# A change to a kernel

A Trainium2 kernel in raw Bass. Each change is traced through the code before it is run; then its result is given, and at the end why.

## The inputs

From the reference program:

~~~python
D_MODEL = 1024
BATCH = 1
SEQ = 512
DEPTH = 2
DEC_BATCH = 8
DEC_SEQ = 8
PAST_LEN = 2048
PAGE_SIZE = 128
N_MIXERS = 2
N_MLA_LAYERS = (DEPTH + N_MIXERS - 1) // N_MIXERS
N_SSM_LAYERS = DEPTH // N_MIXERS
N_HEADS = 16
D_NOPE = 64
D_ROPE = 32
D_V = 64
Q_LORA = 512
KV_LORA = 256
ROPE_THETA = 10000.0
Q_BLOCK = 128
D_IN_MLA = Q_LORA + KV_LORA + D_ROPE
GROUP_SIZE = 16
N_GROUPS = D_MODEL // GROUP_SIZE
STATE_DIM = 64
DT_MIN = 1e-3
DT_MAX = 1e-1
D_FF = 4 * D_MODEL
EPS = 1e-6
kernel_name = "hybrid_mla_s5_decoder_step"
~~~

The reference program's inputs, by name, type and shape:

~~~text
x_prompt: float32 [1, 512, 1024]
x_sample: float32 [8, 8, 1024]
cache_ckv: float32 [1, 160, 128, 256]
cache_kpe: float32 [1, 160, 128, 32]
state_ssm_re: float32 [1, 8, 64, 64]
state_ssm_im: float32 [1, 8, 64, 64]
page_table: int32 [8, 16]
norm_mix: float32 [2, 1024]
norm_mlp: float32 [2, 1024]
norm_final: float32 [1024]
mla_w_in: float32 [1, 1024, 800]
mla_q_norm: float32 [1, 512]
mla_kv_norm: float32 [1, 256]
mla_w_q_up: float32 [1, 512, 1536]
mla_w_kv_up: float32 [1, 256, 2048]
mla_w_o: float32 [1, 1024, 1024]
ssm_a_re: float32 [1, 64, 64]
ssm_a_im: float32 [1, 64, 64]
ssm_log_dt: float32 [1, 64]
ssm_b_re: float32 [1, 64, 64, 16]
ssm_b_im: float32 [1, 64, 64, 16]
ssm_c_re: float32 [1, 64, 16, 64]
ssm_c_im: float32 [1, 64, 16, 64]
ssm_d: float32 [1, 1024]
ssm_w_glu: float32 [1, 1024, 2048]
mlp_w1: float32 [2, 1024, 4096]
mlp_w2: float32 [2, 4096, 1024]
~~~

## The kernel

This version passes the check below. Parts that the changes do not touch are left out, as marked.

~~~python
from contextlib import ExitStack
import math
import concourse.bass as bass
from concourse import mybir
from concourse.alu_op_type import AluOpType as ALU
F32 = mybir.dt.float32
F32R = mybir.dt.float32r
BF16 = mybir.dt.bfloat16
I32 = mybir.dt.int32
ACT = mybir.ActivationFunctionType
AX = mybir.AxisListType
ds = bass.ds
P = 128
D = 1024
KT = D // P
SEQ, DEC_B, DEC_Q = 512, 8, 8
NS = DEC_B * DEC_Q
N = SEQ + NS
HALF = N // 2
HEADS, NOPE, ROPE, DV = 16, 64, 32, 64
QL_D, KV_D = 512, 256
HD = NOPE + ROPE
SCALE = HD ** -0.5
PAIRS = HEADS // 2
BLK = SEQ // P
PAGES, PAGE = 16, 128
PAST = PAGES * PAGE
FF = 4 * D
# ... lines 29 to 33 left out
NC = N // T
PC = SEQ // T
# ... lines 36 to 41 left out
FRONT = 3
RAW = 4
CUT = 2
HI, LO = 0, 1
PASSES = ((HI, (HI, LO)), (LO, (HI,)))
# ... lines 47 to 52 stand in the diff
        self.sem, self.n, self.i, self.stride, self.k = sem, 0, None, 0, 0
    def add(self, k=1):
        if self.i is None:
            self.n += k
        else:
            self.k += k
    def now(self, back=0):
        if self.i is None:
            return self.n - back
        return self.i * self.stride + (self.n + self.k - back)
    def enter(self, i, stride):
        self.i, self.stride, self.k = i, stride, 0
# ... lines 65 to 68 left out
def build(nc, I, O):
    ctx = ExitStack()
    with ctx:
        def sb(name, shape, dt=F32):
            return ctx.enter_context(nc.sbuf_tensor(name, shape, dt))
        def sem(name):
            return ctx.enter_context(nc.semaphore(name))
# ... lines 76 to 79 left out
        arena, zR = sb_with_parts("arena", [P, 18432], [P, FF // P // 2, 2, N], F32R)
        side, hR = sb_with_parts("side", [P, 2 * KT * N], [P, KT, 2, N], F32R)
        xT = sb("xT", [P, KT, N])
        hT = sb("hT", [P, KT, N])
# ... lines 84 to 88 left out
        ropeq = sb("ropeq", [P, N])
        ropek = sb("ropek", [P, N])
# ... lines 91 to 95 left out
        sq = sb("sq", [P, 2, N])
        kpR = sb("kpR", [P, N])
        acc = sb("acc", [P, N])
        rstd = sb("rstd", [P, N])
        tmpa = sb("tmpa", [P, 2, N])
        same = sb("same", [P, GS])
        a8 = sb("a8", [P, 5, GP])
        stat = sb("stat", [P, 36])
# ... lines 104 to 140 left out
        SW = PAST + DEC_Q
# ... lines 142 to 146 left out
        kpT3 = cut_view(3 * 256).rearrange("p (a n) -> p a n", a=3)
        S = view(2 * SW).rearrange("p (a n) -> p a n", a=2)
# ... lines 149 to 200 left out
        bank01 = ctx.enter_context(nc.psum_tensor("bank01", [P, 2, 512], F32))
        bank23 = ctx.enter_context(nc.psum_tensor("bank23", [P, 2, 512], F32))
        bank45 = ctx.enter_context(nc.psum_tensor("bank45", [P, 2, 512], F32))
        bank67 = ctx.enter_context(nc.psum_tensor("bank67", [P, 2, 512], F32))
        bank6, bank7 = bank67[:, 0, :], bank67[:, 1, :]
# ... lines 206 to 226 left out
        h_hi = sem("h_hi")
        h_lo_v = sem("h_lo_v")
# ... lines 229 to 259 left out
        ct_done, ct_hi, ct_sb, kt_a, kt_v = sem("ct_done"), sem("ct_hi"), sem("ct_sb"), sem("kt_a"), sem("kt_v")
        sc_done, sc_sb, dm_ready, d_exp = sem("sc_done"), sem("sc_sb"), sem("dm_ready"), sem("d_exp")
        dt_done, dt_a, dt_v, ov_done, ol_sb, olt_done, olt_sb = (
            sem("dt_done"), sem("dt_a"), sem("dt_v"), sem("ov_done"), sem("ol_sb"), sem("olt_done"), sem("olt_sb"))
        wkvf_in, os_done, os_sb = sem("wkvf_in"), sem("os_done"), sem("os_sb")
# ... lines 265 to 283 left out
        B_MLP = [B_B + 8, B_B + 8 + 64 + 16]
# ... lines 285 to 288 left out
        T_MLP = [T_B + 8, T_B + 8 + 48 + 16]
        T_GLU = T_MLP[0] + 48
        T_OUT = T_MLP[1] + 48
        R_A, R_B, R_MLP, R_GLU, R_END = 0, 8, [16, 32], 24, 40
# ... lines 293 to 340 left out
        def _(sp):
# ... lines 342 to 351 left out
            for half in range(2):
                cols = slice(half * (D // 2), (half + 1) * (D // 2))
# ... lines 354 to 411 left out
            def first_pages(p):
                for j in range(2):
                    g = p * 2 + j
                    dst = pages[:, 0, g, :] if isinstance(g, int) else\
# ... lines 416 to 476 left out
            sp.wait_ge(quarter_used, 4 * (DEC_B - 1))
            sp.dma_start(wkvf[:, :, :], w_kvup).then_inc(wkvf_in, 16)
            sp.wait_ge(kp3_sb, DEC_B)
# ... lines 480 to 482 left out
            def load_mlp(i):
                for half in range(2):
                    n0 = B_MLP[i] + 32 * half
# ... lines 486 to 496 left out
                    if (i, half) == (0, 1):
                        for it in range(4):
                            load_down(it)
                            if it == 1:
                                sp.wait_ge(blk_done, n0)
# ... lines 502 to 533 left out
            for j in (0, 1, BLK):
                sp.wait_ge(fin_y, {0: 1, 1: 2, BLK: 3}[j])
                dst = O["y_prompt"][0, j * P:(j + 1) * P, :] if j < BLK else O["y_sample"].rearrange("b q n -> (b q) n")
                rows = P if j < BLK else NS
                sp.dma_start(dst, ynat[0:rows, j, :]).then_inc(y_out, 16)
            sp.wait_ge(y_out, 16 * (BLK + 1))
        @block.gpsimd
        def _(pool):
# ... lines 542 to 548 left out
            def rest_of_weights(p):
# ... lines 550 to 552 left out
                for h in range(2):
                    for to, at, n in ((0, 0, HD), (96, 80, 16), (112, 64, 16)):
                        pool.tensor_tensor(wqL[:, :, h, to:to + n], wq_raw[h][:, :, at:at + n],
                                           wqH[:, :, h, to:to + n].bitcast(F32), ALU.subtract).then_inc(wq_lo, 1)
# ... lines 557 to 566 left out
            pool.tensor_tensor(bb[:, 0], tw(0), tw(1), ALU.subtract).then_inc(bb_made, 1)
            pool.tensor_tensor(bb[:, 1], tw(2), tw(3), ALU.add).then_inc(bb_made, 1)
# ... lines 569 to 571 left out
            def chunk_of_pair(p, last=False):
# ... lines 573 to 590 left out
                pool.tensor_tensor(Y[:, 0].rearrange("p q n -> p (q n)"), t[0], t[1], ALU.subtract).then_inc(y_made, 1)
                pool.tensor_tensor(Y[:, 1].rearrange("p q n -> p (q n)"), t[2], t[3], ALU.add).then_inc(y_made, 1)
# ... lines 593 to 601 left out
                pool.tensor_tensor(CA[:, 0].rearrange("p q k o -> p (q k o)"), t[0], t[1], ALU.add).then_inc(ca_made, 1)
                pool.tensor_tensor(CA[:, 1].rearrange("p q k o -> p (q k o)"), t[2], t[3], ALU.subtract).then_inc(ca_made, 1)
# ... lines 604 to 642 left out
            def rest_of_hidden(i):
                for half in range(2):
                    z0 = 32 * i + 16 * half
                    with pool.Fori(0, 8) as it:
                        for s in range(2):
# ... lines 648 to 650 left out
                            pool.tensor_tensor(part_of(zR, m, LO), hid[:, s, :], part_of(zR, m, HI).bitcast(F32),
                                               ALU.subtract).then_inc(z_lo, 1)
# ... lines 653 to 674 left out
        def _(pe):
# ... lines 676 to 694 left out
            def first_block():
# ... lines 696 to 699 left out
                for k in range(KT):
                    pe.wait_ge(h_hi, R_A + k + 1)
# ... lines 702 to 717 left out
            def tokens_to_rows(c0, done):
# ... lines 719 to 721 left out
                pe.matmul(bank45[:, 1, 0:NS], stat[:, c0 + BLK:c0 + BLK + 1].to_broadcast([P, P]), ident[:, 0:NS],
                          start=True, stop=True).then_inc(done, 1)
# ... lines 724 to 734 left out
            def block_mm(n, bank, tokens, first, last, s=None, new=None):
# ... lines 736 to 750 left out
                else:
                    for j, (k, wp, xp) in enumerate(steps):
                        if wp == HI and xp == HI:
                            pe.wait_ge(h_hi, new + k + 1)
# ... lines 755 to 848 left out
            def query_product(p, h, banks):
                pe.wait_ge(wq_lo, p * 6 + 6)
                for a in range(2):
                    cols = slice(a * HALF, (a + 1) * HALF)
# ... lines 853 to 946 left out
            def turn_pages(b, par, g):
# ... lines 948 to 953 left out
                pe.wait_ge([kt_a, kt_v][g % 2], b * 4 + g // 2)
                turn_rotary(b, g)
                ins = turn_latents(b, par, g)
                ins.then_inc(ct_done, 1)
            def turn_rotary(b, g):
                for j in range(2):
                    ins = transpose([bank23[:, 1, :], bank7][g % 2][0:3 * ROPE, j * P:(j + 1) * P],
                                    KP3[:, 2 * g + j, :, :].rearrange("p z n -> p (z n)").bitcast(F32))
                return ins
            def turn_latents(b, par, g):
                for j in range(2):
                    for r in range(2):
                        ins = transpose(bank01[:, g % 2, r * 256 + j * P:r * 256 + (j + 1) * P],
                                        pages[:, par, 2 * g + j, r * P:(r + 1) * P])
                return ins
            def turn_new(k):
# ... lines 970 to 972 left out
                cols = slice(SEQ, N) if k == 0 else slice((k - 1) * P, k * P)
                rows = NS if k == 0 else P
                for r in range(2):
                    transpose(bank[0:rows, r * P:(r + 1) * P], ckvT[:, r, cols])
                transpose(bank[0:rows, 256:256 + ROPE], kpR[64:96, cols]).then_inc(nat_done, 1)
            def group_scores(b, par, g):
                n = DEC_Q if g == 8 else 256
                bank = bank45[:, g % 2, 0:n]
                if g < 8:
                    pe.wait_ge(ct_sb, b * 8 + (g + 1))
                    pe.wait_ge([kt_a, kt_v][g % 2], b * 4 + (g // 2 + 1))
                pe.wait_ge(sc_sb, b * 9 + (g - 1 if g >= 2 else 0) + CREDIT)
                new = b * DEC_Q
                cols = slice(new, new + DEC_Q) if isinstance(b, int) else ds(new, DEC_Q)
                first = True
                for wp, parts in PASSES:
                    for xp in parts:
                        for r in range(2):
                            rhs = cT[g % 3][:, xp, r, :] if g < 8 else ckvN[:, xp, r, cols]
                            pe.matmul(bank, QLb[:, par, wp, r, :], rhs, start=first, stop=False)
                            first = False
                rhs = kpT3[0:3 * ROPE, g % 3, :] if g < 8 else kpeN3[0:3 * ROPE, cols]
                ins = pe.matmul(bank, QP3[0:3 * ROPE, par, :], rhs, start=False, stop=(g < 8))
                if g == 8:
                    ins = pe.matmul(bank, ident[:, :], nmask[:, :], start=False, stop=True)
# ... lines 998 to 1006 stand in the diff
                        c0 = (4 * j + t) * P
                        ins = transpose(bank6[:, t * P:(t + 1) * P], S[:, par, c0:c0 + P])
                else:
                    ins = transpose(bank6[0:DEC_Q, 0:P], S[:, par, PAST:PAST + DEC_Q])
# ... lines 1011 to 1030 left out
            def phase(now, old=None, following=None):
# ... lines 1032 to 1034 left out
                for g in range(9):
# ... lines 1036 to 1038 left out
                    if old is None and g <= BLK:
                        turn_new(g)
                    if old is not None:
                        if g in (1, 2, 3, 5):
                            turn_probs(*old, {1: 0, 2: 1, 3: 2, 5: 3}[g])
                        if g in (2, 4, 6):
                            quarter_values(*old, {2: 0, 4: 1, 6: 2}[g])
                        if g == 6:
                            turn_probs(*old, 4)
                        if g == 7:
                            quarter_values(*old, 3)
                            new_values(old[0])
                    if following is not None and g == 7:
                        turn_pages(*following, 0)
                if old is not None:
                    turn_output(old[0])
# ... lines 1055 to 1066 left out
            turn_rotary(0, 0).then_inc(ct_done, 1)
# ... lines 1068 to 1070 left out
            turn_rotary(0, 1).then_inc(ct_done, 1)
# ... lines 1072 to 1081 left out
            pe.wait_ge(olt_sb, DEC_B + CREDIT)
# ... lines 1083 to 1093 left out
            def mlp(i):
                for half in range(2):
                    n0, t0, z0 = B_MLP[i] + 32 * half, T_MLP[i] + 24 * half, 32 * i + 16 * half
# ... lines 1097 to 1101 left out
                    n0, t0 = n0 + 16, t0 + 16
# ... lines 1103 to 1121 left out
            def tokens_down(t):
# ... lines 1123 to 1127 left out
                transpose([bank6, bank7][t % 2][0:NS, 0:P], gained[:, t % 2, SEQ:N]).then_inc(fin_t, 1)
# ... lines 1129 to 1225 left out
        def _(act):
            for s in (sig_ready, o_sb, p_exp, sc_sb, dt_a, yt_sb):
                act.sem_inc(s, CREDIT)
            def copy(out, in_, scale=1.0):
                return act.activation(out, in_, ACT.Copy, scale=scale)
# ... lines 1231 to 1233 left out
            def cut_scaled(m, v):
                act.activation(hR[:, m, HI, :], xT[:, m, :], ACT.Identity, scale=vecs[:, v + m:v + m + 1])\
                    .then_inc(h_hi, 1)
# ... lines 1237 to 1250 left out
            act.activation(nat[0:GP, 2, 2:4], nat[0:GP, 2, 0:2], ACT.Exp).then_inc(aprep, 1)
            act.wait_ge(dprep, 1)
            act.activation(nat[0:GP, 25, :], nat[0:GP, 23, :], ACT.Exp)
# ... lines 1254 to 1256 left out
            copy(vecs[:, :], bank45[:, 1, 0:VROWS]).then_inc(head_sb, 1)
            act.wait_ge(head_done, 2)
            copy(xT[:, :, SEQ:N], bank45[:, 0, :].rearrange("p (k n) -> p k n", k=KT)).then_inc(head_sb, 1)
            act.wait_ge(head_sb, 1)
            act.wait_ge(head_sb, 2)
            def square_tokens(t):
                rows = P if t < BLK else NS
                act.activation(xnat[0:rows, t, :], xnat[0:rows, t, :], ACT.Square,
                               accum_out=stat[0:rows, t:t + 1]).then_inc(ssx_ready, 1)
            def c_turned(a):
                act.wait_ge(c_done, a + 1)
                for half in range(2):
                    ins = copy(Cp[64 * half:64 * half + 64, a, :, :].rearrange("p (b q) o -> p b q o", b=2),
# ... lines 1270 to 1272 left out
            def cut_block(n, raw=None, place=None):
                raw = n % RAW if raw is None else raw
                place = n % CUT if place is None else place
# ... lines 1276 to 1279 left out
                act.activation(wR[:, place, HI, :, :], wraw[:, raw, :, :], ACT.Copy).then_inc(w_hi, 1)
            def cut_queries_of(p):
                act.wait_ge(wq_in, p * 32 + 32)
                if not (isinstance(p, int) and p == 0):
                    act.wait_ge(q_done, p * 2)
                for h in range(2):
# ... lines 1286 to 1294 stand in the diff
                copy(xT[:, k, 0:SEQ], bank67[:, k % 2, :]).then_inc(tile_free, 1)
                act.wait_ge(tile_free, k + 1)
                cut_scaled(k, V_MIX)
                if k == 2:
                    cut_block(0)
# ... lines 1300 to 1303 left out
            for m in range(6):
# ... lines 1305 to 1314 left out
                if m < 2:
                    copy(halves(ckvT[:, m, :]), src).then_inc(tile_free, 1)
# ... lines 1317 to 1321 left out
                if m == 2:
                    act.wait_ge(r0_stat, 2)
                    act.activation(stat[:, BLK + 1:2 * BLK + 2], stat[:, BLK + 1:2 * BLK + 2], ACT.Sqrt).then_inc(r0_root, 1)
                    act.wait_ge(const_in, 16 * 5)
                    act.wait_ge(head_in, 16 * 7)
                    copy(ident16[:, :], ident[:, :]).then_inc(mask_cut, 1)
                    copy(cmask16[:, :], cmask[:, :]).then_inc(mask_cut, 1)
                if m == 4:
                    cut_queries_of(0)
                if m == 5:
                    act.wait_ge(pw_done, 1)
                    copy(PW[:, 0:16, :].rearrange("p a q -> p (a q)"), bank45[:, 0, :])
                    copy(a8[:, 2:5, :].rearrange("p a q -> p (a q)"), bank45[:, 1, 4 * GP:7 * GP])
                    copy(PW[:, 16:20, :].rearrange("p a q -> p (a q)"), bank45[:, 1, 0:4 * GP]).then_inc(pw_sb, 1)
# ... lines 1336 to 1338 left out
            def unit_exp(p, u):
                n = (UNITS[u][1] + 1) * P
                act.wait_ge(nm_ready, p * 8 + (u + 1))
                act.activation(score_banks[u % 3][:, 0:n], score_banks[u % 3][:, 0:n], ACT.Exp,
                               bias=stat[:, u % 3:u % 3 + 1],
                               accum_out=stat[:, 3 + u % 3:4 + u % 3]).then_inc(p_exp, 1)
# ... lines 1345 to 1350 left out
            def heads_out(p):
                act.wait_ge(pv_done, p * 8 + 8 + CREDIT)
                copy(hT[:, ds(p, 1), 0:SEQ].rearrange("p o n -> p (o n)"), bank45[:, 0, :]).then_inc(o_sb, 2)
# ... lines 1354 to 1359 left out
            def chunk_inputs(p):
                act.wait_ge(kd_done, p + CREDIT)
                for half in range(2):
                    rows = slice(64 * half, 64 * half + 64)
                    copy(bbD[rows, :, :, GS * half:GS * half + GS], bb[rows, :, ds(p * QC, QC), :]).then_inc(bbD_sb, 1)
            def cut_keys(b, par):
# ... lines 1366 to 1369 left out
                if not (isinstance(b, int) and b == 0):
                    act.wait_ge(ct_done, b * 8)
                copy(KP3[:, :, 0:2, :], KP[:, par, :, :].unsqueeze(2).to_broadcast([P, PAGES, 2, ROPE])).then_inc(kp3_hi, 1)
            def cut_queries(b, par):
                cols = slice(b * P, (b + 1) * P) if isinstance(b, int) else ds(b * P, P)
                copy(QP3[0:ROPE, par, :], QPE[0:ROPE, cols])
                copy(QP3[2 * ROPE:3 * ROPE, par, :], QPE[0:ROPE, cols])
                copy(QLb[:, par, HI, :, :], QL[:, :, cols]).then_inc(qh_ready, 1)
# ... lines 1378 to 1384 left out
            def tokens_out(k):
# ... lines 1386 to 1389 left out
                copy(kpeNat[0:rows, (k - 1) % (BLK + 1), :], bank[0:rows, KV_D:KV_D + ROPE]).then_inc(nat_sb, 1)
            def keys_out(p, par):
                act.wait_ge(k_done, p + 1)
                for h in range(2):
                    copy(kT[par][0:NOPE, h, :], bank6[64 * h:64 * h + 64, :]).then_inc(k_sb, 1)
            def up_keys_out(p, bank):
                act.wait_ge(uk_done, p + 1 + CREDIT)
                copy(ukT[0:NOPE, :, :].rearrange("p a n -> p (a n)"), bank[0:NOPE, :]).then_inc(uk_sb, 1)
# ... lines 1398 to 1438 left out
            def pages_turned(b, par, g):
                act.wait_ge(ct_done, b * 8 + (g + 1))
                if not (isinstance(b, int) and b == 0 and g < 3):
                    act.wait_ge(sc_done, ring_free(b, g))
                copy(cT[g % 3][:, HI, :, :].rearrange("p r n -> p (r n)"), bank01[:, g % 2, :]).then_inc(ct_hi, 1)
                if g % 2 == 0:
                    copy(kpT3[0:3 * ROPE, g % 3, :], bank23[0:3 * ROPE, 1, 0:256]).then_inc(kt_a, 1)
            def score_copy(b, par, g):
                if g == 0:
                    act.wait_ge(dt_done, b * 5 - 5 + CREDIT if not isinstance(b, int) else
                                max(b - 1, 0) * 5 + CREDIT)
                n = DEC_Q if g == 8 else 256
# ... lines 1451 to 1466 stand in the diff
                        if g == 6:
                            cut_queries(*following)
                        if g == 7:
# ... lines 1470 to 1479 stand in the diff
                act.wait_ge(dt_done, b * 5 + (j + 1) + CREDIT)
                if j < 4:
                    copy(PT[:, 4 * j:4 * j + 4, :].rearrange("p g n -> p (g n)"), bank6[:, :]).then_inc(dt_a, 1)
                else:
                    copy(PTN[0:DEC_Q, :], bank6[0:DEC_Q, 0:P]).then_inc(dt_a, 1)
            pages_turned(0, 0, 0)
            heads_out(PAIRS - 1)
            pages_turned(0, 0, 1)
            phase((0, 0), None, (1, 1))
            cut_block(B_B)
            with act.Fori(0, DEC_B // 2 - 1) as i:
# ... lines 1491 to 1501 stand in the diff
                    act.wait_ge(tile_free, t0)
                    with act.Fori(0, 4) as it:
                        for s in range(4):
                            n = it * 4 + (n0 + s)
                            cut_block(n + 1, (n0 + s + 1) % RAW, (n0 + s + 1) % CUT)
# ... lines 1507 to 1511 left out
                            act.activation(part_of(zR, it * 4 + s, HI), hid[:, s % 2, :], ACT.Copy).then_inc(z_hi, 1)
                    n0, t0 = n0 + 16, t0 + 16
# ... lines 1514 to 1518 left out
                    def down(it):
                        for j in range(2):
                            for c in range(2):
                                n = it * 4 + (n0 + 2 * j + c)
                                if isinstance(n, int) and n + 1 == B_END:
                                    continue
                                cut_block(n + 1, (n0 + 2 * j + c + 1) % RAW, (n0 + 2 * j + c + 1) % CUT)
# ... lines 1526 to 1549 left out
                    else:
                        with act.Fori(0, 4) as it:
                            down(it)
            def tokens_down(t):
                act.wait_ge(fin_t, t + 1)
# ... lines 1555 to 1561 stand in the diff
                cut_scaled(m, V_MLP)
                act.wait_ge(sq_used, Q_MLP0 + m - 1)
                act.activation(sq[:, m % 2, :], xT[:, m, :], ACT.Square).then_inc(sq_ready, 1)
            mlp(0)
            act.wait_ge(var_ready, 3)
            act.activation(rstd[:, 0:NC], rstd[:, 0:NC], ACT.Sqrt).then_inc(rstd_ready, 1)
            def decay_of(g):
# ... lines 1569 to 1571 left out
                copy(decay[g % 2][:, 0:q1 - q0, :, 1:SEG],
                     a8[:, 4, q0:q1].unsqueeze(2).unsqueeze(2).to_broadcast([P, q1 - q0, 2, SEG - 1])).then_inc(decay_sb, 1)
            act.wait_ge(h0_done, 1)
            copy(Z[:, :, :, PC:NC].rearrange("p q a b -> p a b q"),
                 bank6[:, :].rearrange("p (a b q) -> p a b q", a=2, b=DEC_B)).then_inc(h0_sb, 1)
            decay_of(0)
            decay_of(1)
            for k in range(KT):
                act.wait_ge(xs_done, k + 1)
                src = pair[k % 2][:, :, 0:4 * NC].rearrange("p h (z c) -> p h z c", c=NC)
                for s in range(SEGS):
                    copy(X[:, s, 4 * k:4 * k + 4].rearrange("p (h q) a j -> p h (q a) j", h=2), src[:, :, :, SEG * s:SEG * s + SEG])
                copy(XF[:, 4 * k:4 * k + 4].rearrange("p (h q) a b -> p h (q a) b", h=2), src[:, :, :, PC:NC]).then_inc(xs_sb, 1)
            def chunk_outputs(k):
# ... lines 1586 to 1588 left out
                for half in range(2):
                    ins = copy(ystage[k % 2][0:NC, :, :].rearrange("p t (q a o) -> p a q t o", a=2, o=GS)[:, half],
# ... lines 1591 to 1594 left out
            for k in range(KT):
# ... lines 1596 to 1600 left out
                act.activation(halves(hT[:, k, :]), bank45[:, :, 0:HALF], ACT.Gelu_apprx_tanh).then_inc(g_sb, 1)
            act.wait_ge(f_done, 1)
            copy(fstage[:, 0:512], bank7[:, :]).then_inc(f_sb, 1)
            copy(fstage[0:GP, 512:512 + 2 * P], bank6[0:GP, 0:2 * P]).then_inc(f_sb, 1)
            act.wait_ge(yc_done, KT)
            cut_tokens(zR[:, KT:, :, :], g_sb, 0)
# ... lines 1607 to 1618 left out
            act.activation(stat[:, 35:36], ones[:, 0:1], ACT.Sqrt)
# ... lines 1620 to 1623 left out
            act.activation(stat[:, 0:BLK], stat[:, 0:BLK], ACT.Sqrt)
            act.activation(stat[0:NS, BLK:BLK + 1], stat[0:NS, BLK:BLK + 1], ACT.Sqrt).then_inc(rstd_ready, 1)
            act.wait_ge(rstd_ready, 4)
            act.wait_ge(fin_sb, KT)
            for j in (2, 3):
                act.activation(ynat[:, j, :], ynat[:, j, :], ACT.Copy, scale=stat[:, j:j + 1]).then_inc(fin_ya, 1)
# ... lines 1630 to 1633 left out
        def _(dve):
            for s in (ql_sb, olt_sb, z_ready, p_sb, kd_sb, dt_v):
                dve.sem_inc(s, CREDIT)
            step = Tally(dstep)
            def own(ins):
                step.add()
                return ins.then_inc(dstep, 1)
            def settle():
                dve.wait_ge(dstep, step.now())
# ... lines 1643 to 1646 left out
            def add_square(n, place):
                dve.wait_ge(sq_ready, n + 1)
                dve.wait_ge(sq_used, n)
                tt(acc[:, :], acc[:, :], sq[:, place, :], ALU.add).then_inc(sq_used, 1)
            def inverse(n):
                dve.wait_ge(ss_done, n + 1)
                own(dve.tensor_scalar(halves(rstd[:, :]), bank45[:, :, 0:HALF], 1.0 / D, EPS, ALU.mult, ALU.add))
# ... lines 1654 to 1661 stand in the diff
                dve.wait_ge(h_hi, n0 + k + 1)
                dve.scalar_tensor_tensor(out=hR[:, k, LO, :], in0=xT[:, k, :], scalar=vecs[:, v + k:v + k + 1],
                                         in1=hR[:, k, HI, :].bitcast(F32), op0=ALU.mult, op1=ALU.subtract)\
                    .then_inc(h_lo_v, 1)
            def cut_rest(n, raw=None, place=None):
                raw = n % RAW if raw is None else raw
                place = n % CUT if place is None else place
                dve.wait_ge(w_hi, n + 1)
                tt(wR[:, place, LO, :, :], wraw[:, raw, :, :], wR[:, place, HI, :, :].bitcast(F32), ALU.subtract)\
                    .then_inc(w_lo, 1)
            def rest_of_latent(r):
                dve.wait_ge(cq_hi, r + 1)
                dve.wait_ge(w_lo, (4, 5, 7, 7)[r])
                for a in range(2):
                    ins = dve.scalar_tensor_tensor(out=cq_lo[r][a], in0=in_banks[(r + 2) % 3][:, a, 0:HALF],
                                                   scalar=vecs[:, V_Q + r:V_Q + r + 1],
                                                   in1=cqH[:, r, a * HALF:(a + 1) * HALF].bitcast(F32),
                                                   op0=ALU.mult, op1=ALU.subtract)
                ins.then_inc(tile_free, 1)
            dve.memset(stat[:, 0:BLK + 1], 0.0).then_inc(r0_stat, 1)
# ... lines 1682 to 1691 left out
            own(dve.tensor_scalar(t1, th, 1.0 / (2 * math.pi), magic, ALU.mult, ALU.add))
            settle()
            own(dve.tensor_scalar(t1, t1, -magic, None, ALU.add))
            settle()
            c1, c2 = 6.28125, 2029.0 / 2 ** 20
            for part in (c1, c2, 2 * math.pi - c1 - c2):
                own(dve.scalar_tensor_tensor(out=th, in0=t1, scalar=-part, in1=th, op0=ALU.mult, op1=ALU.add))
# ... lines 1699 to 1743 left out
            tt(kpR[:, :], sq[:, 0, :], sq[:, 1, :], ALU.add).then_inc(sq_used, 2)
            dve.wait_ge(ssx_ready, BLK + 1)
            r0 = stat[:, BLK + 1:2 * BLK + 2]
            own(dve.tensor_scalar(r0, stat[:, 0:BLK + 1], 1.0 / D, EPS, ALU.mult, ALU.add))
            settle()
            dve.reciprocal(r0, r0).then_inc(r0_stat, 1)
# ... lines 1750 to 1766 left out
            dve.tensor_scalar(v0e[:, SEQ:N], bank45[:, 1, 0:NS], EPS / D, EPS * EPS, ALU.mult, ALU.add).then_inc(rows_sb, 1)
# ... lines 1768 to 1776 left out
            tt(ropek[64:128, SEQ:N], ropek[64:128, SEQ:N], bank45[64:128, 1, 0:NS], ALU.mult).then_inc(rows_sb, 1)
            powers(4)
            dve.tensor_copy(t1, pi(8)).then_inc(powers_ready, 1)
            def latent_rstd(n, width):
# ... lines 1781 to 1784 left out
                dve.reciprocal(rstd[:, :], rstd[:, :]).then_inc(var_ready, 1)
# ... lines 1786 to 1839 left out
            def queries_out(p, par, h, banks):
                dve.wait_ge(q_done, p * 2 + (h + 1))
                tt(halves(qT[par][:, h, :]), banks[:, :, 0:HALF], halves(ropeq[:, :]), ALU.mult).then_inc(qn_sb, 1)
                tt(swapped_part[:, h, :], banks[96:128, 1, HALF - NS:HALF], ropeq[96:128, SEQ:N], ALU.mult).then_inc(qn_sb, 1)
            def rotary_rows(p, par):
                dve.wait_ge(qn_sb, p * 4 + 4)
                for h in range(2):
                    tt(QPE[0:ROPE, :].rearrange("p (t h) -> p t h", h=HEADS)[:, :, ds(p * 2 + h, 1)],
                       qT[par][64:96, h, SEQ:N].unsqueeze(2), swapped_part[:, h, :].unsqueeze(2), ALU.add).then_inc(ql_sb, 1)
# ... lines 1849 to 1854 left out
            def values_out(p):
                dve.wait_ge(v_done, p + 1)
                dve.wait_ge(pv_done, p * 8 + CREDIT)
                dve.tensor_copy(V[:, :, :].rearrange("p t n -> p (t n)"), bank7[:, :]).then_inc(v_sb, 1)
            def lags_out(p):
                dve.wait_ge(kd_done, p + 1 + CREDIT)
                dve.wait_ge(kd_out, p * (16 * T) + CREDIT)
                dve.scalar_tensor_tensor(out=kdc[:, P:P + GS], in0=same[:, :], scalar=vecs[:, ds(p + V_D, 1)],
                                         in1=bank7[:, 0:GS], op0=ALU.mult, op1=ALU.add)
                dve.tensor_copy(kdc[:, P + GS:2 * P], bank7[:, GS:P]).then_inc(kd_sb, 1)
# ... lines 1865 to 1898 left out
            with dve.Fori(0, PAIRS // 2 - 1) as i:
                step.enter(i, 2 * 8)
                pair_of_heads(i * 2 + 1, 1)
                pair_of_heads(i * 2 + 2, 0)
                step.leave(PAIRS // 2 - 1)
            pair_of_heads(PAIRS - 1, 1, last=True)
            def rest_of_keys(b, par):
                dve.wait_ge(kp3_hi, b + 1)
                tt(KP3[:, :, 2, :], KP[:, par, :, :], KP3[:, :, 0, :].bitcast(F32), ALU.subtract).then_inc(kp3_sb, 1)
            def rest_of_queries(b, par):
                dve.wait_ge(qh_ready, b + 1)
                cols = slice(b * P, (b + 1) * P) if isinstance(b, int) else ds(b * P, P)
# ... lines 1911 to 1921 stand in the diff
                own(dve.tensor_reduce(stat[:, 6 + 9 * par + g:7 + 9 * par + g], S[:, par, g * 256:g * 256 + n],
                                      AX.X, ALU.max))
                if g == 8:
                    settle()
                    dve.tensor_reduce(stat[:, 24 + par:25 + par], stat[:, 6 + 9 * par:15 + 9 * par], AX.X, ALU.max,
                                      negate=True).then_inc(dm_ready, 1)
            def probs_out(b, j):
                if j == 1:
                    dve.wait_ge(ov_done, b + CREDIT)
# ... lines 1931 to 1938 stand in the diff
                dve.tensor_scalar(OLn[:, :], bank23[:, 0, 0:256], stat[:, 28 + par:29 + par], None, ALU.mult)\
                    .then_inc(ol_sb, 1)
            def latent_turned(b):
                dve.wait_ge(olt_done, b + 1 + CREDIT)
                out = OLT[:, :, b, :] if isinstance(b, int) else OLT[:, :, ds(b, 1), :].rearrange("p r o n -> p r (o n)")
                dve.tensor_copy(out, bank6[:, 0:256].rearrange("p (r n) -> p r n", r=2)).then_inc(olt_sb, 1)
            def phase(now, old=None, following=None):
                for g in range(9):
# ... lines 1947 to 1949 left out
                    if old is not None:
                        if g in (2, 5):
                            probs_out(old[0], {2: 1, 5: 3}[g])
                        if g == 7:
                            latent_out(*old)
                    if following is not None:
# ... lines 1956 to 1961 left out
                if old is not None:
                    latent_turned(old[0])
                if following is not None:
                    rest_of_pages(*following, 1)
            dve.wait_ge(new_hi, 1)
            tt(ckvN[:, LO, :, :], ckvT[:, :, SEQ:N], ckvN[:, HI, :, :].bitcast(F32), ALU.subtract).then_inc(new_sb, 1)
            tt(kpeN3[2 * ROPE:3 * ROPE, :], kpR[64:96, SEQ:N], kpeN3[2 * ROPE:3 * ROPE, :].bitcast(F32), ALU.subtract)\
                .then_inc(new_sb, 1)
            rest_of_queries(0, 0)
            rest_of_keys(0, 0)
            rest_of_pages(0, 0, 0)
            lags_out(PAIRS - 1)
            rest_of_pages(0, 0, 1)
# ... lines 1975 to 1987 stand in the diff
                x = row(xT, m)
                tt(halves(x), halves(x), pair[j][:, :, 0:HALF], ALU.add).then_inc(tile_free, 1)
            def residual_scaled(m, j, k):
                x = row(xT, m)
                tt(halves(scaled), pair[j][:, :, 0:HALF], halves(rstd[:, :]), ALU.mult).then_inc(part_add, 1)
                dve.wait_ge(part_add, k + 1)
                tt(x, x, scaled, ALU.add).then_inc(tile_free, 1)
            temps = tmpa.rearrange("p a n -> p (a n)")
            def square_turn(n):
# ... lines 1997 to 2005 left out
                own(tt(c2, tv[0], tv[1], ALU.subtract))
                settle()
            def more_turns(n, lo, count):
# ... lines 2009 to 2015 left out
                own(tt(R[:, 0, :, n + lo:n + lo + count], tv[0], tv[1], ALU.subtract))
                own(tt(R[:, 1, :, n + lo:n + lo + count], tv[2], tv[3], ALU.add))
# ... lines 2018 to 2041 left out
            def mlp(i):
                for half in range(2):
                    n0, t0, z0 = B_MLP[i] + 32 * half, T_MLP[i] + 24 * half, 32 * i + 16 * half
                    with dve.Fori(0, 4) as it:
                        for s in range(4):
                            n = it * 4 + (n0 + s)
                            cut_rest(n + 1, (n0 + s + 1) % RAW, (n0 + s + 1) % CUT)
# ... lines 2049 to 2051 left out
                    n0, t0 = n0 + 16, t0 + 16
# ... lines 2053 to 2057 left out
                    def down(it):
                        for j in range(2):
                            for c in range(2):
                                n = it * 4 + (n0 + 2 * j + c)
                                if isinstance(n, int) and n + 1 == B_END:
                                    continue
                                cut_rest(n + 1, (n0 + 2 * j + c + 1) % RAW, (n0 + 2 * j + c + 1) % CUT)
                                if (i, half) == (0, 1):
                                    if it == j == c == 0:
                                        dve.wait_ge(blk_done, n0)
                                    state_turns(it * 4 + 2 * j + c)
                            dve.wait_ge(blk_done, it * 4 + (n0 + 2 * j + 2))
# ... lines 2070 to 2074 left out
                            down(it)
                    else:
                        final = (i, half) == (1, 1)
                        with dve.Fori(0, 4 - final) as it:
                            down(it)
# ... lines 2080 to 2086 stand in the diff
                residual(m, (T_B + m) % 2)
                rest_scaled(R_MLP[0], m, V_MLP)
                add_square(Q_MLP0 + m, m % 2)
            mlp(0)
            dve.wait_ge(ss_done, 4)
            own(dve.tensor_scalar(rstd[:, 0:NC], bank45[:, 0, 0:NC], 1.0 / D, EPS, ALU.mult, ALU.add))
            settle()
            dve.reciprocal(rstd[:, 0:NC], rstd[:, 0:NC]).then_inc(var_ready, 1)
# ... lines 2095 to 2106 left out
            def group_states(g):
                t0, t1 = TILES_OF[g]
                qs, qn = slice(4 * t0, 4 * t1), 4 * (t1 - t0)
# ... lines 2110 to 2124 left out
                own(tt(x(0), tv[0], tv[1], ALU.subtract))
                own(tt(x(1), tv[2], tv[3], ALU.add))
# ... lines 2127 to 2150 left out
                tt(Z[:, qs, 1, SEG + 1:PC], last(tv[2]), last(tv[3]), ALU.subtract).then_inc(z_state, 1)
# ... lines 2152 to 2179 left out
            for m in range(KT):
# ... lines 2181 to 2188 left out
                tt(x, x, g.rearrange("p (s c) -> p s c", s=T), ALU.add).then_inc(x_new, 1)
# ... lines 2190 to 2197 left out
            dve.reciprocal(stat[0:NS, BLK:BLK + 1], stat[0:NS, BLK:BLK + 1]).then_inc(var_ready, 1)
            dve.wait_ge(rstd_ready, 4)
            dve.wait_ge(fin_sb, KT)
            for j in (0, 1):
                dve.tensor_scalar(ynat[:, j, :], ynat[:, j, :], stat[:, j:j + 1], None, ALU.mult).then_inc(fin_y, 1)
# ... lines 2203 to 2215 left out
    half = ROPE // 2
# ... lines 2217 to 2244 left out
~~~

## The check

Each version is built for the chip and then run in the instruction-level simulator with its race detector on. The run must end, and the outputs must be finite and agree with the reference within bounds. A version can fail by a data race, a semaphore race, a deadlock, NaN or inf, wrong values, a read of memory that it has not written, or a refusal by the build. The simulator fills memory that was never written with NaN and refuses most reads of bytes that still belong to an earlier tile. The race detector takes semaphore waits and drains, with what follows from them, as order. Queue order serves between TensorE's matmuls and transposes, except in the row-tile case below; on another engine it does not order a compute instruction's write after an earlier compute instruction's read, whatever the distance. It also counts as data races, when nothing orders them, two engines on one PSUM bank and 32-partition quadrant, reads included; two matmuls from different row tiles of one tiling mode into one bank and quadrant; and two Pool instructions in which different Q7 cores both read or both write the same 16 partitions, the cores being counted from each operand's start partition. A wait on an engine's compute instruction covers its earlier compute instructions. Most reads of SBUF or PSUM bytes last written under another tensor's name are refused, padding included.

## Change 1, to the kernel above

~~~diff
--- before.py
+++ after.py
@@ -47,6 +47,7 @@
 V_MIX, V_MLP, V_FIN, V_Q, V_KV, V_D = 0, 16, 32, 40, 44, 46
 VROWS = 54
 AHEAD = 2
+OPEN_SLOTS = 3
 CREDIT = 1
 class Tally:
     def __init__(self, sem):
@@ -998,9 +999,11 @@
                 ins.then_inc(sc_done, 1)
             def turn_probs(b, par, j):
                 if j == 0:
-                    pe.wait_ge(d_exp, b + 1)
+                    pe.wait_ge(d_exp, b * 2 + 1)
                     pe.wait_ge(olt_sb, b + CREDIT)
                 else:
+                    if j == 2:
+                        pe.wait_ge(d_exp, b * 2 + 2)
                     probs_turned(b, j - 1)
                 if j < 4:
                     for t in range(4):
@@ -1286,9 +1289,9 @@
                     for to, at, n in ((0, 0, HD), (96, 80, 16), (112, 64, 16)):
                         ins = act.activation(wqH[:, :, h, to:to + n], wq_raw[h][:, :, at:at + n], ACT.Copy)
                 ins.then_inc(wq_hi, 1)
-            def cut_tokens(dst, ready, r0):
-                for k in range(KT):
-                    act.wait_ge(ready, r0 + k + 1 if r0 is not None else 1)
+            def cut_tokens(dst, ready, r0, done=0):
+                for k in range(done, KT):
+                    act.wait_ge(ready, r0 + k + 1 if r0 is not None else done + 1)
                     act.activation(dst[:, k, HI, :], hT[:, k, :], ACT.Copy).then_inc(h_hi, 1)
             for k in range(KT):
                 act.wait_ge(tile_done, k + 1)
@@ -1451,16 +1454,19 @@
                 act.wait_ge(sc_done, b * 9 + (g + 1) + CREDIT)
                 copy(S[:, par, g * 256:g * 256 + n], bank45[:, g % 2, 0:n]).then_inc(sc_sb, 1)
             def phase(now, old=None, following=None):
-                if old is not None:
-                    softmax(*old)
                 for g in range(9):
                     if g + 2 < 8:
                         pages_turned(*now, g + 2)
+                    if old is not None and g == 0:
+                        softmax(*old, 0)
+                    if old is not None and g == 1:
+                        probs_out(old[0], 0)
+                        softmax(*old, 1)
                     score_copy(*now, g)
                     if old is None and g <= BLK:
                         tokens_out(g)
-                    if old is not None and g in (1, 3, 6):
-                        probs_out(old[0], {1: 0, 3: 2, 6: 4}[g])
+                    if old is not None and g in (3, 6):
+                        probs_out(old[0], {3: 2, 6: 4}[g])
                     if following is not None:
                         if g == 5:
                             cut_keys(*following)
@@ -1470,10 +1476,12 @@
                             pages_turned(*following, 0)
                 if following is not None:
                     pages_turned(*following, 1)
-            def softmax(b, par):
+            def softmax(b, par, half):
                 act.wait_ge(dm_ready, b + 1)
-                act.activation(S[:, par, :], S[:, par, :], ACT.Exp, bias=stat[:, 24 + par:25 + par],
-                               accum_out=stat[:, 26 + par:27 + par]).then_inc(d_exp, 1)
+                cols = slice(half * (PAST // 2), SW if half else PAST // 2)
+                total = 26 + par + 4 * half
+                act.activation(S[:, par, cols], S[:, par, cols], ACT.Exp, bias=stat[:, 24 + par:25 + par],
+                               accum_out=stat[:, total:total + 1]).then_inc(d_exp, 1)
             def probs_out(b, j):
                 if j == 0:
                     act.wait_ge(ov_done, b + CREDIT)
@@ -1491,11 +1499,18 @@
                 phase((i * 2 + 1, 1), (i * 2, 0), (i * 2 + 2, 0))
                 phase((i * 2 + 2, 0), (i * 2 + 1, 1), (i * 2 + 3, 1))
             phase((DEC_B - 1, 1), (DEC_B - 2, 0))
-            softmax(DEC_B - 1, 1)
-            for j in (0, 2, 4):
-                probs_out(DEC_B - 1, j)
+            softmax(DEC_B - 1, 1, 0)
+            probs_out(DEC_B - 1, 0)
+            softmax(DEC_B - 1, 1, 1)
+            probs_out(DEC_B - 1, 2)
+            for k in range(OPEN_SLOTS):
+                act.activation(zR[:, k, HI, 0:SEQ], hT[:, k, 0:SEQ], ACT.Copy).then_inc(os_sb, 1)
+            probs_out(DEC_B - 1, 4)
             act.wait_ge(os_done, 1)
-            copy(hT[:, :, SEQ:N], bank01[:, 0, :].rearrange("p (k n) -> p k n", k=KT)).then_inc(os_sb, 1)
+            samples_out = bank01[:, 0, :].rearrange("p (k n) -> p k n", k=KT)
+            for k in range(OPEN_SLOTS):
+                act.activation(zR[:, k, HI, SEQ:N], samples_out[:, k, :], ACT.Copy).then_inc(h_hi, 1)
+            copy(hT[:, OPEN_SLOTS:KT, SEQ:N], samples_out[:, OPEN_SLOTS:KT, :]).then_inc(os_sb, 1)
             def mlp(i):
                 for half in range(2):
                     n0, t0, z0 = B_MLP[i] + 32 * half, T_MLP[i] + 24 * half, 32 * i + 16 * half
@@ -1555,7 +1570,7 @@
                 copy(ynat[:, 0:BLK, t * P:(t + 1) * P], bank45[:, t % 2, :].rearrange("p (t n) -> p t n", t=BLK))
                 copy(ynat[0:NS, BLK, t * P:(t + 1) * P], [bank6, bank7][t % 2][0:NS, 0:P]).then_inc(fin_sb, 1)
             act.wait_ge(out_sem, 16 * 5)
-            cut_tokens(zR, os_sb, None)
+            cut_tokens(zR, os_sb, None, OPEN_SLOTS)
             for m in range(KT):
                 cut_block(B_B + m + 1)
                 act.wait_ge(tile_free, T_B + m + 1)
@@ -1654,8 +1669,8 @@
                 settle()
                 own(dve.reciprocal(rstd[:, :], rstd[:, :]))
                 settle()
-            def rest_of(n0, dst):
-                for k in range(KT):
+            def rest_of(n0, dst, done=0):
+                for k in range(done, KT):
                     dve.wait_ge(h_hi, n0 + k + 1)
                     tt(dst[:, k, LO, :], hT[:, k, :], dst[:, k, HI, :].bitcast(F32), ALU.subtract).then_inc(h_lo_v, 1)
             def rest_scaled(n0, k, v):
@@ -1911,11 +1926,12 @@
                 tt(QP3[ROPE:2 * ROPE, par, :], QPE[0:ROPE, cols], QP3[0:ROPE, par, :].bitcast(F32), ALU.subtract)\
                     .then_inc(qp_ready, 1)
             def rest_of_pages(b, par, g):
+                if g % 2 == 1:
+                    dve.wait_ge(ct_done, b * 8 + (g + 1))
+                    dve.tensor_copy(kpT3[0:3 * ROPE, g % 3, :], bank7[0:3 * ROPE, 0:256]).then_inc(kt_v, 1)
                 dve.wait_ge(ct_hi, b * 8 + (g + 1))
                 tt(cT[g % 3][:, LO, :, :].rearrange("p r n -> p (r n)"), bank01[:, g % 2, :],
                    cT[g % 3][:, HI, :, :].rearrange("p r n -> p (r n)").bitcast(F32), ALU.subtract).then_inc(ct_sb, 1)
-                if g % 2 == 1:
-                    dve.tensor_copy(kpT3[0:3 * ROPE, g % 3, :], bank7[0:3 * ROPE, 0:256]).then_inc(kt_v, 1)
             def group_max(b, par, g):
                 n = DEC_Q if g == 8 else 256
                 dve.wait_ge(sc_sb, b * 9 + (g + 1) + CREDIT)
@@ -1931,8 +1947,10 @@
                 dve.wait_ge(dt_done, b * 5 + (j + 1) + CREDIT)
                 dve.tensor_copy(PT[:, 4 * j:4 * j + 4, :].rearrange("p g n -> p (g n)"), bank6[:, :]).then_inc(dt_v, 1)
             def latent_out(b, par):
-                dve.wait_ge(d_exp, b + 1)
-                own(dve.reciprocal(stat[:, 28 + par:29 + par], stat[:, 26 + par:27 + par]))
+                dve.wait_ge(d_exp, b * 2 + 2)
+                own(tt(stat[:, 28 + par:29 + par], stat[:, 26 + par:27 + par], stat[:, 30 + par:31 + par], ALU.add))
+                settle()
+                own(dve.reciprocal(stat[:, 28 + par:29 + par], stat[:, 28 + par:29 + par]))
                 settle()
                 dve.wait_ge(ov_done, b + 1 + CREDIT)
                 dve.wait_ge(olt_done, b + CREDIT)
@@ -1975,13 +1993,16 @@
             phase((0, 0), None, (1, 1))
             cut_rest(B_B)
             with dve.Fori(0, DEC_B // 2 - 1) as i:
-                step.enter(i, 2 * (9 + 1))
+                step.enter(i, 2 * (9 + 2))
                 phase((i * 2 + 1, 1), (i * 2, 0), (i * 2 + 2, 0))
                 phase((i * 2 + 2, 0), (i * 2 + 1, 1), (i * 2 + 3, 1))
                 step.leave(DEC_B // 2 - 1)
             phase((DEC_B - 1, 1), (DEC_B - 2, 0))
             for j in (1, 3):
                 probs_out(DEC_B - 1, j)
+            for k in range(OPEN_SLOTS):
+                dve.wait_ge(os_sb, k + 1)
+                tt(zR[:, k, LO, 0:SEQ], hT[:, k, 0:SEQ], zR[:, k, HI, 0:SEQ].bitcast(F32), ALU.subtract)
             latent_out(DEC_B - 1, 1)
             latent_turned(DEC_B - 1)
             def residual(m, j):
@@ -2080,7 +2101,12 @@
                         if final:
                             down(3)
             clear_acc()
-            rest_of(R_B, zR)
+            samples_out = bank01[:, 0, :].rearrange("p (k n) -> p k n", k=KT)
+            for k in range(OPEN_SLOTS):
+                dve.wait_ge(h_hi, R_B + k + 1)
+                tt(zR[:, k, LO, SEQ:N], samples_out[:, k, :], zR[:, k, HI, SEQ:N].bitcast(F32), ALU.subtract)\
+                    .then_inc(h_lo_v, 1)
+            rest_of(R_B, zR, OPEN_SLOTS)
             for m in range(KT):
                 cut_rest(B_B + m + 1)
                 dve.wait_ge(blk_done, B_B + m + 1)
~~~

### Trace

1. The diff, hunk by hunk.
- H1: new constant `OPEN_SLOTS = 3`.
- H2 (PE `turn_probs`): `d_exp` waits become `2b+1` at j=0 and `2b+2` at j=2.
- H3 (ACT `cut_tokens`): `done` offset; with `r0=None` the wait becomes `done+1`.
- H4 (ACT `phase`): softmax halves at g=0 and g=1; `probs_out(.,0)` moves before `score_copy(1)`.
- H5 (`softmax`): columns 0:1024 and 1024:2056 of `S`; sums into `stat` 26+par and 30+par.
- H6 (ACT tail): early writes of `zR[:,0:3,HI,0:SEQ]` counted on `os_sb`; three reads of `bank01[:,0]` counted on `h_hi`; `hT` copy for k=3..7 only.
- H7: `cut_tokens(zR, os_sb, None, 3)`.
- H8 (DVE `rest_of`): `done` offset.
- H9 (`rest_of_pages`): the `kpT3` copy from `bank7` moves first and waits on `ct_done`.
- H10 (`latent_out`): waits `2b+2`, adds the two sums, one more `own`.
- H11: tally stride 22; DVE writes `zR[:,0:3,LO,0:SEQ]` after `os_sb`.
- H12: DVE reads `bank01[:,0]` for k=0..2 after `h_hi`; `rest_of(R_B, zR, 3)`.

2. `d_exp` counts. Batch b now adds two increments, both from ACT: b=0 gives 1, 2; b=3 gives 7, 8; b=7 gives 15, 16. `turn_probs` j=0 reads columns 0:512 and j=1 512:1024, both inside half 0, covered by `2b+1`. j=2 reads 1024:1536, j=3 1536:2048, j=4 2048:2056, all behind `2b+2`. Every transposed column has its exponential first.

3. Is there a cycle in the new phase order? ACT at g=1 runs `pages_turned(3)`, then `probs_out(old,0)`, which waits `dt_done >= 5b+1+CREDIT`. PE at g=1 reaches `turn_probs(old,0)` after the unprinted lines 1036 to 1038. If these hold `group_scores(now,1)`, its wait is `sc_sb >= 9b+CREDIT`, which does not need `score_copy(1)`. `turn_probs(old,0)` needs `d_exp = 2b+1`, issued at ACT g=0. `pages_turned(3)` stood before `probs_out` in the old order too. `turn_probs(.,2)` at PE g=3 needs half 1, issued at ACT g=1. The printed waits form no cycle.

4. The sums. `total` is 26, 27 for half 0 and 30, 31 for half 1, inside `stat[P,36]`. The printed users are 0..9, 6..25, 28, 29 and 35; uses on unprinted lines cannot be seen. DVE adds 26+par and 30+par after `2b+2`, settles, inverts in place, settles. Rewrite by batch b+2: its softmax waits `dm_ready >= b+3`, which DVE raises at g=8 of phase b+2, after `latent_out(b)` at g=7 of phase b+1. That chain orders the read before the overwrite.

5. Tally. A phase with `old` has 9 `own` calls from `group_max` and now 2 from `latent_out`: 11, twice per trip, 22. The stride agrees.

6. H9. The `bank7` read waits `ct_done >= 8b+g+1`, which is the increment on the last latent transpose, issued after `turn_rotary`; TensorE order covers the rotary transposes. PE rewrites `bank7` only after `kt_v >= 4b+g//2`, unchanged. ACT does not read `bank7` here. The write side is weaker: `kpT3[g%3]` was last read by `group_scores(g-3)`, and the old `ct_hi` wait carried ACT's `sc_done >= ring_free(b,g)`. Now the order must come from DVE's earlier `group_max` wait on `sc_sb` or from PE order through `ct_done`. If `turn_pages(g)` is issued after `group_scores(g-3)`, the wait on the later PE instruction covers it; `turn_pages(following,0)` at g=7 fits that pattern. The deciding lines (1036 to 1038, 1947 to 1949, 1956 to 1961) are left out.

7. H9 and `bank01[:,g%2]`. PE's next write to that bank must follow DVE's subtract, which is now issued after the `kt_v` increment. `group_scores` waits `ct_sb >= 8b+g+1`, and the waits in lines 948 to 953 are not printed. This remains undecided by the printed lines.

8. `os_sb` counts. ACT gives 1, 2, 3 for the early copies and 4 for the `hT` copy. DVE waits 1, 2, 3 for k=0, 1, 2; `cut_tokens` waits `done+1 = 4`. All increments come from one engine. `h_hi` gets R_B+1..R_B+3 (9, 10, 11) from the PSUM copies and 12..16 from `cut_tokens`; the total of 8 is unchanged, as is that of `h_lo_v`.

9. Early `zR` writes. `zR` shares `arena` with the views of the decode stage. Slot k is 2×576 floats, so three slots cover floats 0..3455. They are written while `PT`, `PTN` and `S` of batch 7 are still live. Most of the layout of the views (lines 104 to 140, 142 to 146 and 149 to 200) is left out, so an overlap is neither shown nor excluded. `hT[:,k,0:SEQ]` comes from `heads_out`, an ACT write, followed by many waited-on ACT increments. The `LO` prompt writes on DVE carry no increment, but the later `h_lo_v` increment on DVE covers them.

10. ACT reads of `bank01[:,0,:]`. After `act.wait_ge(os_done, 1)` ACT issues four readers of that one bank:
- A0: columns 0:64, `h_hi` to 9
- A1: columns 64:128, to 10
- A2: columns 128:192, to 11
- A3: `copy(hT[:, OPEN_SLOTS:KT, SEQ:N], samples_out[:, OPEN_SLOTS:KT, :])`, columns 192:512, `os_sb` to 4

`bank01` is `[P,2,512]` fp32, so index 0 is one 2 KiB bank, and every reader spans all 128 partitions.

11. DVE reads of the same bank. For k=0: `dve.wait_ge(h_hi, R_B + k + 1)` is 9, then `tt(..., samples_out[:,0,:], ...)`. The wait orders this read after A0 only. A1, A2 and A3 do not wait on `h_lo_v` or on any DVE step of this loop. For k=1 the wait of 10 leaves A2 and A3 open; for k=2 the wait of 11 leaves A3 open. In the old code only ACT read this bank, and DVE took its values from `hT`.

12. Does an earlier DVE wait cover A3? Printed DVE code between the tail and this loop is `latent_out(7)`, `latent_turned(7)`, function definitions and `clear_acc()`. The first two precede `os_done`, since PE waits `olt_sb >= DEC_B + CREDIT` first. DVE's `os_sb` waits stop at 3. The body of `clear_acc` is left out; no printed line ties it to `os_sb = 4`. The Trainium skill, "PSUM — Partial Sum Buffer", states that two engines on one bank and quadrant collide even when both read and even at disjoint columns. The check counts this as a data race. DVE's read at k=0 is unordered with A1 to A3.

13. Operand legality. The DVE subtract has one PSUM input and one SBUF input, all starting at partition 0. ACT writes `zR` HI from PSUM as it writes it from SBUF elsewhere. Shapes are [128,64] on each side. No refusal follows.

14. Weighing. Steps 2 to 5, 8 and 13 close. Steps 6, 7 and 9 rest on unprinted lines and are only possible faults; an overlap in step 9 would come earlier but is not shown. Steps 10 to 12 show a missing order between ACT and DVE on `bank01[:,0]` from printed lines, on every schedule. The forecast is a data race in the form of a PSUM bank conflict.

Verdict before the run: it fails with a data race (chance of passing: 5 in 100).

### Result

The version failed with a data race.

~~~text
PsumBankConflict: PSUM bank conflict (core 0): DVE READ(bank01) and the earlier Activation READ(bank01) both use PSUM bank 0, partitions 0-31, and nothing orders them: the earlier instruction is Activation instruction #570 and engine DVE is only synchronized with Activation instructions through #567.
Prior Instruction I-11225 : ACT Activation out=[dt.float32@hT_set+2240:[[4608, 128], [576, 5], [1, 64]]] in=[dt.float32@bank01_set+192:[[1024, 128], [1, 320]], 0, 1, 0] func=ActivationFunctionType.Copy  update:S[os_sb]++1
Current Instruction I-13366 : DVE TensorTensor wait:S[h_hi]>=9 out=[dt.float32r@arena_parts_49_set+1088:[[18432, 128], [1, 64]]] in=[dt.float32@bank01_set:[[1024, 128], [1, 64]], dt.float32@arena_parts_49_set+512:[[18432, 128], [1, 64]]] op=AluOpType.subtract  update:S[h_lo_v]++1
~~~

## Trying a fix

Steps 10 to 12 found it: DVE's k=0 subtract, waiting `h_hi` >= 9, meets A3, instruction #570, the `bank01` read at +192, while DVE is synchronized only through #567, A0. One wait for `os_sb` = 4 covers A1 to A3 for all three slots.

~~~diff
--- before.py
+++ after.py
@@ -2103,4 +2103,5 @@
             clear_acc()
             samples_out = bank01[:, 0, :].rearrange("p (k n) -> p k n", k=KT)
+            dve.wait_ge(os_sb, OPEN_SLOTS + 1)
             for k in range(OPEN_SLOTS):
                 dve.wait_ge(h_hi, R_B + k + 1)
~~~

A3 raises `os_sb` to 4 and follows A0 to A2 on ACT, so every ACT read of that bank precedes DVE's first. A3 waits on no DVE step of this loop, so no cycle arises. The main risk is a TensorE write into `bank01` on left-out lines, released by `h_hi` alone before DVE's reads end; the first projection tile likely uses the other pair. That leaves a pass the likelier outcome. Chance of passing: 78 in 100.

The patched version passed the check.

The run confirms that, with the added wait, the check finds no fault; it was not run on a chip. The patch cures the fault: every ACT read of this result ends before DVE's first. The overlap that it removes, between DVE's subtracts of the sample columns and A1 to A3, is the one that the rule forbids, and the three `h_hi` waits in that loop become redundant. The forecast's remark on the first projection tile was a guess at left-out lines. Its words "every ACT read of that bank" are too wide: the order holds for A0 to A3, since `rest_of_pages` had already read the bank on DVE in the decode phases.

## Why change 1 failed

The deciding rule stands in the check and in the Trainium skill, "PSUM — Partial Sum Buffer": two engines on one bank and quadrant collide, reads against reads included, even at disjoint columns. Before the change only ACT read this result from PSUM, and DVE took its values from `hT` in SBUF.

A chip would be harmed where the reads overlap: that page reports error status 1004 and that colliding readers mostly get wrong data.

The trace in hindsight. One remark in step 11 is too wide: that only ACT read this bank in the old code holds for the result after `os_done`, since DVE's `rest_of_pages` already read `bank01[:, g % 2, :]` in the decode phases. Step 6 puts the `ct_done` increment on the last latent transpose; for groups 0 and 1 of batch 0 the printed `turn_rotary(0, 0).then_inc(ct_done, 1)` and `turn_rotary(0, 1).then_inc(ct_done, 1)` put it on a rotary one. The wait covers the `bank7` transposes either way. Steps 10 to 12 decided the case and, apart from the remark in step 11, hold. Step 12 rested partly on the unprinted `clear_acc`; the message bears out that nothing there ordered DVE's read after A3. Steps 3, 6, 7 and 9 rested on left-out lines, and step 4 on unseen `stat` users, so step 14 counts steps 3 and 4 as closed too readily. The patched version differs by one wait and keeps all that code, so the check finds no fault in the `kpT3` move, the `bank01[:, g % 2, :]` reuse or the early `zR` writes; that settles nothing about the chip.

To carry over. When a change gives a PSUM bank an access from a second engine, check that it is ordered, before or after, with every access of the first engine to that bank and quadrant, not only with the instruction whose output it consumes. Disjoint columns and read-only access do not exempt the pair.
